# Moving the output-projection weights and neighbouring overlays in SBUF, with a small spacer tensor ahead of them

A Trainium2 kernel in raw Bass, reviewed for correctness before it was run.

## The reference

~~~python
import math
import jax, jax.numpy as jnp
from jax import lax
import numpy as np
D_MODEL = 1024
BATCH = 1
SEQ = 2048
DEPTH = 1
DEC_BATCH = 8
DEC_SEQ = 8
PAST_LEN = 16384
PAGE_SIZE = 128
N_MEM = 256
MIX_WIDTH = 2 * D_MODEL
ML_WIDTH = D_MODEL
ML_HEADS = 4
ML_HEAD_DIM = ML_WIDTH // ML_HEADS
CONV_CH = D_MODEL // 2
CONV_K = 3
XA_WIDTH = D_MODEL // 2
XA_HEADS = 4
XA_HEAD_DIM = XA_WIDTH // XA_HEADS
CHUNK = 64
EPS = 1e-6
IN_SIZES = [ML_WIDTH] * 5 + [ML_HEADS, ML_HEADS] + [CONV_CH] * 4 + [XA_WIDTH] * 2
IN_COLS = sum(IN_SIZES)
kernel_name = "hybrid_mlstm_shortconv_memxattn_step"
def rms_norm(x, g):
    xf = x.astype(jnp.float32)
    r = lax.rsqrt(jnp.mean(xf * xf, axis=-1, keepdims=True) + EPS)
    return (xf * r).astype(x.dtype) * g
def split_in(p):
    idx = [int(c) for c in np.cumsum(IN_SIZES)[:-1]]
    return jnp.split(p, idx, axis=-1)
def mlstm_chunkwise(q, k, v, i_pre, logf, C0, n0, m0):
    out_dtype = q.dtype
    f32 = jnp.float32
    B, T, H, d = q.shape
    L = math.gcd(T, CHUNK)
    nc = T // L
    def to_chunks(a):
        a = a.astype(f32).reshape((B, nc, L) + a.shape[2:])
        return jnp.moveaxis(a, 1, 0)
    xs = tuple(to_chunks(a) for a in (q, k, v, i_pre, logf))
    causal = jnp.tril(jnp.ones((L, L), dtype=bool))
    def step(carry, inp):
        C, n, m = carry
        qb, kb, vb, ib, fb = inp
        F = jnp.moveaxis(jnp.cumsum(fb, axis=1), 1, 2)
        ig = jnp.moveaxis(ib, 1, 2)
        Dm = ig[:, :, None, :] + F[:, :, :, None] - F[:, :, None, :]
        Dm = jnp.where(causal, Dm, -jnp.inf)
        inter = m[:, :, None] + F
        m_t = jnp.maximum(inter, jnp.max(Dm, axis=-1))
        S = jnp.einsum('bthd,bshd->bhts', qb, kb) * jnp.exp(Dm - m_t[..., None])
        w_inter = jnp.exp(inter - m_t)
        num = (w_inter[..., None] * jnp.einsum('bthd,bhde->bhte', qb, C)
               + jnp.einsum('bhts,bshe->bhte', S, vb))
        den = w_inter * jnp.einsum('bthd,bhd->bht', qb, n) + jnp.sum(S, axis=-1)
        h = num / jnp.maximum(jnp.abs(den), jnp.exp(-m_t))[..., None]
        m_new = m_t[:, :, -1]
        F_L = F[:, :, -1]
        w_C = jnp.exp(m + F_L - m_new)
        w_s = jnp.exp(ig + F_L[..., None] - F - m_new[..., None])
        C_new = w_C[..., None, None] * C + jnp.einsum('bhs,bshd,bshe->bhde', w_s, kb, vb)
        n_new = w_C[..., None] * n + jnp.einsum('bhs,bshd->bhd', w_s, kb)
        return (C_new, n_new, m_new), jnp.moveaxis(h, 1, 2)
    (C, n, m), hs = lax.scan(step, (C0.astype(f32), n0.astype(f32), m0.astype(f32)), xs)
    h = jnp.moveaxis(hs, 0, 1).reshape(B, T, H, d)
    return (h.astype(out_dtype), C.astype(out_dtype), n.astype(out_dtype), m.astype(out_dtype))
def memory_kv(mem, g_mem, w_mem_kv):
    B = mem.shape[0]
    kv = rms_norm(mem, g_mem) @ w_mem_kv
    mk, mv = jnp.split(kv, 2, axis=-1)
    return (mk.reshape(B, N_MEM, XA_HEADS, XA_HEAD_DIM), mv.reshape(B, N_MEM, XA_HEADS, XA_HEAD_DIM))
def hybrid_layer(x, mem_k, mem_v, C0, n0, m0, conv0,
                 g_norm, w_in, b_if, g_head, conv_w, conv_b, w_out):
    B, T, _ = x.shape
    xn = rms_norm(x, g_norm)
    proj = xn @ w_in
    (q, k, v, o_pre, z_ml, i_pre, f_pre,
     b_g, c_g, xc, z_cv, q_x, z_x) = split_in(proj)
    heads = lambda a: a.reshape(B, T, ML_HEADS, ML_HEAD_DIM)
    i_pre = i_pre + b_if[:ML_HEADS]
    logf = jax.nn.log_sigmoid(f_pre + b_if[ML_HEADS:])
    h, C, n, m = mlstm_chunkwise(heads(q), heads(k) * (ML_HEAD_DIM ** -0.5), heads(v),
                                 i_pre, logf, C0, n0, m0)
    h = jax.nn.sigmoid(heads(o_pre)) * h
    h = rms_norm(h, g_head.reshape(ML_HEADS, ML_HEAD_DIM))
    y_ml = h.reshape(B, T, ML_WIDTH) * jax.nn.silu(z_ml)
    u = c_g * xc
    ext = jnp.concatenate([conv0.astype(u.dtype), u], axis=1)
    yc = conv_b + sum(conv_w[j] * ext[:, j:j + T] for j in range(CONV_K))
    y_cv = b_g * yc * jax.nn.silu(z_cv)
    conv_new = ext[:, T:]
    qx = q_x.reshape(B, T, XA_HEADS, XA_HEAD_DIM)
    s = jnp.einsum('bthd,bshd->bhts', qx, mem_k).astype(jnp.float32) * (XA_HEAD_DIM ** -0.5)
    p = jax.nn.softmax(s, axis=-1).astype(x.dtype)
    y_xa = jnp.einsum('bhts,bshd->bthd', p, mem_v).reshape(B, T, XA_WIDTH) * jax.nn.silu(z_x)
    y = jnp.concatenate([y_ml, y_cv, y_xa], axis=-1) @ w_out
    return (x + y, C, n, m, conv_new)
def setup_inputs(seed: int = 0) -> dict:
    key = jax.random.key(seed)
    ks = jax.random.split(key, 20)
    nrm = jax.random.normal
    f32 = jnp.float32
    x_prompt = nrm(ks[0], (BATCH, SEQ, D_MODEL), f32)
    x_sample = nrm(ks[1], (DEC_BATCH, DEC_SEQ, D_MODEL), f32)
    state_mlstm_C = 0.05 * nrm(ks[2], (DEPTH, DEC_BATCH, ML_HEADS, ML_HEAD_DIM, ML_HEAD_DIM), f32)
    state_mlstm_n = 0.5 * nrm(ks[3], (DEPTH, DEC_BATCH, ML_HEADS, ML_HEAD_DIM), f32)
    state_mlstm_m = jax.random.uniform(ks[4], (DEPTH, DEC_BATCH, ML_HEADS), f32, 0.0, 4.0)
    state_conv = 0.5 * nrm(ks[5], (DEPTH, DEC_BATCH, CONV_K - 1, CONV_CH), f32)
    cache_mem_k = nrm(ks[6], (DEPTH, DEC_BATCH, N_MEM, XA_HEADS, XA_HEAD_DIM), f32)
    cache_mem_v = nrm(ks[7], (DEPTH, DEC_BATCH, N_MEM, XA_HEADS, XA_HEAD_DIM), f32)
    mem_prompt = nrm(ks[8], (BATCH, N_MEM, D_MODEL), f32)
    g_norm = 1.0 + 0.05 * nrm(ks[9], (DEPTH, D_MODEL), f32)
    w_in = nrm(ks[10], (DEPTH, D_MODEL, IN_COLS), f32) * D_MODEL ** -0.5
    forget_bias = jnp.tile(jnp.linspace(3.0, 6.0, ML_HEADS, dtype=f32), (DEPTH, 1))
    b_if = jnp.concatenate([0.1 * nrm(ks[11], (DEPTH, ML_HEADS), f32),
                            forget_bias + 0.1 * nrm(ks[12], (DEPTH, ML_HEADS), f32)], axis=-1)
    g_head = 1.0 + 0.05 * nrm(ks[13], (DEPTH, ML_WIDTH), f32)
    conv_w = nrm(ks[14], (DEPTH, CONV_K, CONV_CH), f32) * CONV_K ** -0.5
    conv_b = 0.02 * nrm(ks[15], (DEPTH, CONV_CH), f32)
    g_mem = 1.0 + 0.05 * nrm(ks[16], (DEPTH, D_MODEL), f32)
    w_mem_kv = nrm(ks[17], (DEPTH, D_MODEL, 2 * XA_WIDTH), f32) * D_MODEL ** -0.5
    w_out = nrm(ks[18], (DEPTH, MIX_WIDTH, D_MODEL), f32) * MIX_WIDTH ** -0.5
    g_final = 1.0 + 0.05 * nrm(ks[19], (D_MODEL,), f32)
    return {"x_prompt": x_prompt, "x_sample": x_sample,
            "state_mlstm_C": state_mlstm_C, "state_mlstm_n": state_mlstm_n,
            "state_mlstm_m": state_mlstm_m, "state_conv": state_conv,
            "cache_mem_k": cache_mem_k, "cache_mem_v": cache_mem_v,
            "mem_prompt": mem_prompt,
            "g_norm": g_norm, "w_in": w_in, "b_if": b_if, "g_head": g_head,
            "conv_w": conv_w, "conv_b": conv_b, "g_mem": g_mem, "w_mem_kv": w_mem_kv,
            "w_out": w_out, "g_final": g_final}
def reference(x_prompt, x_sample, state_mlstm_C, state_mlstm_n, state_mlstm_m, state_conv,
              cache_mem_k, cache_mem_v, mem_prompt,
              g_norm, w_in, b_if, g_head, conv_w, conv_b, g_mem, w_mem_kv, w_out, g_final):
    Bp = x_prompt.shape[0]
    dt = x_prompt.dtype
    hp, hs = x_prompt, x_sample
    Cp_l, np_l, mp_l, cvp_l, mkp_l, mvp_l = [], [], [], [], [], []
    Cs_l, ns_l, ms_l, cvs_l = [], [], [], []
    for l in range(DEPTH):
        lw = (g_norm[l], w_in[l], b_if[l], g_head[l], conv_w[l], conv_b[l], w_out[l])
        mk_p, mv_p = memory_kv(mem_prompt, g_mem[l], w_mem_kv[l])
        C0 = jnp.zeros((Bp, ML_HEADS, ML_HEAD_DIM, ML_HEAD_DIM), dt)
        n0 = jnp.zeros((Bp, ML_HEADS, ML_HEAD_DIM), dt)
        m0 = jnp.zeros((Bp, ML_HEADS), dt)
        cv0 = jnp.zeros((Bp, CONV_K - 1, CONV_CH), dt)
        hp, Cp, np_, mp, cvp = hybrid_layer(hp, mk_p, mv_p, C0, n0, m0, cv0, *lw)
        hs, Cs, ns, ms, cvs = hybrid_layer(hs, cache_mem_k[l], cache_mem_v[l],
                                           state_mlstm_C[l], state_mlstm_n[l],
                                           state_mlstm_m[l], state_conv[l], *lw)
        Cp_l.append(Cp); np_l.append(np_); mp_l.append(mp); cvp_l.append(cvp)
        mkp_l.append(mk_p); mvp_l.append(mv_p)
        Cs_l.append(Cs); ns_l.append(ns); ms_l.append(ms); cvs_l.append(cvs)
    y_prompt = rms_norm(hp, g_final)
    y_sample = rms_norm(hs, g_final)
    return (y_prompt, y_sample,
            jnp.stack(Cp_l), jnp.stack(np_l), jnp.stack(mp_l), jnp.stack(cvp_l),
            jnp.stack(mkp_l), jnp.stack(mvp_l),
            jnp.stack(Cs_l), jnp.stack(ns_l), jnp.stack(ms_l), jnp.stack(cvs_l))
_drawn_inputs = setup_inputs
def setup_inputs(seed=0):
    import zlib
    import numpy as np
    out = dict(_drawn_inputs(seed))
    spreads = {}
    factors = {'g_head': 2.912, 'conv_b': 8.0, 'cache_mem_k': 3.737, 'cache_mem_v': 2.917}
    for name, (base, spread) in spreads.items():
        noise = np.random.default_rng([zlib.crc32(name.encode()), seed]).standard_normal(out[name].shape)
        drawn = base * np.exp(spread * noise) if base else spread * noise
        out[name] = __import__('jax').numpy.asarray(drawn.astype(out[name].dtype))
    for name, factor in factors.items():
        out[name] = (out[name] * factor).astype(out[name].dtype)
    return out
~~~

## The kernel before

This version passed the check below.

Parts that the change does not touch are left out, as marked.

~~~python
from contextlib import ExitStack
import concourse.bass as bass
from concourse import mybir
F32 = mybir.dt.float32
F32R = mybir.dt.float32r
ALU = mybir.AluOpType
ACT = mybir.ActivationFunctionType
AX = mybir.AxisListType
P = 128
D = 1024
KD = D // P
T = 2048
DB, DT = 8, 8
TS = DB * DT
TT = T + TS
NT = T // P
H = 4
HD = 256
XD = 128
CC = 512
NM = 256
EPS = 1e-6
MASKED = -1e30
XA_SCALE = XD ** -0.5
K_SCALE = HD ** -0.5
COL_QK, COL_TM, COL_IF, COL_CV = 0, 2048, 5120, 5128
COL_XA = COL_CV + 4 * CC
KM = 8
SQ = 32
WORK_PARTS = [(0, 1024), (1024, 1536), (1536, 2048)]
class Semaphores:
    def __init__(self, nc, stage):
        self.nc, self.made, self.stage = nc, {}, stage
    def __getitem__(self, name):
        if name not in self.made:
            self.made[name] = self.nc.alloc_semaphore(f"{name}_{self.stage}")
        return self.made[name]
def wait(eng, sem, value):
    if isinstance(value, int) and value <= 0:
        return
    eng.wait_ge(sem, value)
def layer(nc, x_prompt, x_sample, st_C, st_n, st_m, st_conv, mem_k, mem_v, mem_prompt,
          g_norm, w_in, b_if, g_head, conv_w, conv_b, g_mem, w_mem_kv, w_out, g_final,
          y_prompt, y_sample, C_prompt, n_prompt, m_prompt, conv_prompt, mk_prompt, mv_prompt,
          C_sample, n_sample, m_sample, conv_sample):
    ctx = ExitStack()
    with ctx:
        S, X, M = (Semaphores(nc, stage) for stage in ("proj", "attend", "recur"))
        ctx.enter_context(nc.allow_non_contiguous_dma(reason="small states and gates change their layout"))
        def dram(name, shape):
            return nc.dram_tensor(name, shape, F32, kind="Internal").ap()
        def sb(c, name, shape, dt=F32, side="left"):
            return c.enter_context(nc.sbuf_tensor(name, shape, dt, side=side))
        w = dict(
            qk=dram("scr_qk", (16, P, TT)), xa=dram("scr_xa", (8, P, TT)), vo=dram("scr_vo", (16, P, TS)), vob=dram("scr_vob", (3, T // SQ, SQ, SQ, SQ)), z=dram("scr_z", (8, P, TT)),
            yc=dram("scr_yc", (4, P, TT)), acc=dram("scr_acc", (TT, D)),
            gate=dram("scr_gate", (16, TT)), negr=dram("scr_negr", (H, TT)),
            a=dram("scr_a", (H, TT)), g=dram("scr_g", (H, TT)), ws=dram("scr_ws", (H, TT)),
            em=dram("scr_em", (H, TT)), last=dram("scr_last", (2, H * NT)), mprev=dram("scr_mprev", (H * NT,)),
            mkT=dram("scr_mkT", (P, H, NM)),
            wc=dram("scr_wc", (H * NT + H * DB,)))
        bank = [ctx.enter_context(nc.psum_tensor(f"bank{i}", [P, 512], F32)) for i in range(8)]
        ident = sb(ctx, "ident", [P, P])
        columns = gate_columns(lambda *a: sb(ctx, *a))
        def overlay(at, name, shape, dt=F32):
            with ExitStack() as c:
                if at:
                    sb(c, "to_" + name, [P, at // 4])
                return sb(c, name, shape, dt)
        last_y = overlay(0, "last_y", [P, 2, KM, P], F32R)
        raw = sb(ctx, "raw", [P, KD, 512])
        work = sb(ctx, "work", [P, 2112])
        xf = overlay(0, "xf", [P, 7, 4, HALF])
        wide = overlay(0, "m_wide", [P, 8 * D])
        syhl = overlay(4 * D, "m_s_y", [P, 2, 8, TS], F32R)
        convw = sb(ctx, "convw", [P, 2, 4, D], F32R)
        yh, yl = (overlay(137216 + 4 * D * i, name, [P, KM, P], F32R) for i, name in enumerate(("out_yh", "out_yl")))
        block = ctx.enter_context(nc.Block())
        with ExitStack() as c01:
            wstage = sb(c01, "wstage", [P, D])
            spare = sb(c01, "spare", [P, 640])
            xh = sb(c01, "xh", [P, 7, 4, HALF], F32R)
            with ExitStack() as c:
                sb(c, "xl_front", [P, 28 * HALF - (SLOTS + 2) * D])
                rows = sb(c, "rows", [P, SLOTS, D])
                gm, junk = sb(c, "gm", [P, D]), sb(c, "junk", [P, D])
            xl = sb(c01, "xl", [P, 7, 4, HALF], F32R)
            with ExitStack() as c:
                project(nc, block, S, X, lambda *a: sb(c, *a), bank, ident, w, xf, convw, wstage, xh, xl, rows, gm, junk, raw, work, yh, yl,
                        columns, x_prompt, x_sample, g_norm, mem_prompt, g_mem, w_mem_kv, mk_prompt, mv_prompt, w_in, w_out, b_if,
                        g_head, conv_w, conv_b, st_conv, st_m, conv_prompt, conv_sample, m_prompt, m_sample)
        area = sb(ctx, "area", [P, AREA])
        nT = sb(ctx, "nT", [P, 2, DB * H])
        mask, smask = sb(ctx, "mask", [P, P]), sb(ctx, "smask", [P, 4 * DT])
        kv = overlay(0, "s_kv", [P, 16, D])
        wmh, wml = sb(ctx, "wm_h", [P, KM, D], F32R), sb(ctx, "wm_l", [P, KM, D], F32R)
        late_w = tuple(overlay(4 * 4 * D * i, name, [P, 4, D], F32R) for i, name in enumerate(("x_wx_h", "x_wx_l")))
        res = overlay(46176, "x_res", [P, 2, D])
        attend(nc, block, S, X, overlay, bank, w, ident, raw, work, convw, area, nT, mask, smask, kv, late_w, res, yh, yl, wmh, wml,
               work[:, 2104:2112], mem_k, mem_v, mv_prompt, w_out, x_prompt, x_sample, st_n)
        recur(nc, block, X, M, overlay, bank, w, ident, raw, last_y, work, wide, syhl, area, nT, mask, smask, columns, late_w, res, yh, yl,
              wmh, wml, g_final, st_C, C_prompt, n_prompt, C_sample, n_sample, y_prompt, y_sample)
def gate_columns(sb):
    return dict(gc=sb("gc", [P, H, NT]), wsc=sb("wsc", [P, H, NT]), emc=sb("emc", [P, H, NT]), wcb=sb("wcb", [P, H * NT]),
                sg=sb("sg", [P, 3, 2, H]))
def qk_tiles(raw):
    return raw.ap().rearrange("p k n -> p (k n)").rearrange("p (s f t) -> p s f t", s=2, f=16)
def late_weights(raw):
    return raw.ap().rearrange("p (k a) n -> p k (a n)", a=2)
def tile_rows(ap, t):
    return ap[t * P:(t + 1) * P, :]
def row_bcast(v, n):
    return v.partition_broadcast(n)
HALF = 352
PASS = 2 * HALF
PASSES = TT // PASS
ROW_TILES = [[(PASS * s + max(0, P * i - 64 * (s == 1)), 64 if i == (5, 0, 5)[s] else P) for i in range(6)]
             for s in range(PASSES)]
PRODUCTS = ("A11 B11", "S1 T1", "S2 T2", "A12 B21", "S3 T3", "S4 B22", "A22 T4")
A11, S1, S2, A12, S3, S4, A22 = range(7)
HOME = {(0, 0): A11, (0, 1): A12, (1, 0): S3, (1, 1): A22}
def pieces(s, tile):
    a, n = ROW_TILES[s][tile]
    at = a - PASS * s
    out = []
    for half in range(2):
        lo, hi = max(at, HALF * half), min(at + n, HALF * (half + 1))
        if lo < hi:
            out.append((half, lo - HALF * half, hi - lo, lo - at))
    return out
def x_rows(x_prompt, x_sample, s, tile):
    a, n = ROW_TILES[s][tile]
    return x_prompt[0, a:a + n, :] if a < T else x_sample.rearrange("b t d -> (b t) d")
NR = 8
SLOTS = 7
WARM = 30
ORDER = [("v", 0), ("gate", 0), ("v", 1), ("u", 0), ("qk", 0), ("cv", 0), ("qk", 1), ("u", 1), ("qk", 2), ("cv", 1),
         ("qk", 3), ("u", 2), ("qk", 4), ("cv", 2), ("qk", 5), ("u", 3), ("qk", 6), ("cv", 3), ("qk", 7), ("z", 0),
         ("v", 2), ("z", 1), ("v", 3), ("z", 2), ("o", 0), ("z", 3), ("o", 1), ("zx", 0), ("o", 2), ("zx", 1),
         ("o", 3), ("qx", 0), ("qx", 1)]
PAIRS = [job for job in ORDER if job[0] != "gate"]
UNITS_A_PASS = len(ORDER)
JOBS = [(s, kind, i) for s in range(PASSES) for kind, i in ORDER]
FIRST_COLUMN = {"qk": COL_QK, "v": COL_TM, "o": COL_TM + D, "z": COL_TM + 2 * D, "qx": COL_XA, "zx": COL_XA + 512}
LOADS, SQUARES, NORMS, BACKS, SUMS = 3, 4, 5, 6, 27
EVERY = 4
def raw_pairs(raw):
    return raw.ap().rearrange("p k n -> p (k n)").rearrange("p (r k n) -> p r k n", r=2, k=KD)
def pair_weights(w_in, kind, i):
    rows = w_in[0].rearrange("(k p) n -> p k n", p=P)
    if kind in ("u", "cv"):
        first, second = {"u": (1, 2), "cv": (0, 3)}[kind]
        return [(slice(P * j, P * (j + 1)), rows[:, :, COL_CV + a * CC + P * i:COL_CV + a * CC + P * (i + 1)])
                for j, a in enumerate((first, second))]
    at = FIRST_COLUMN[kind] + 2 * P * i
    return [(slice(0, 2 * P), rows[:, :, at:at + 2 * P])]
class Chain:
    def __init__(self, eng, sem, base=0):
        self.eng, self.sem, self.base, self.n = eng, sem, base, 0
    def step(self, instruction):
        instruction.then_inc(self.sem, 1)
        self.n += 1
    def sync(self):
        wait(self.eng, self.sem, self.base + self.n)
class Counts:
    def __init__(self):
        blocks = pairs = convs = 0
        last = [0] * 7
        loads, stores = [0, 0], [[0, 0], [0, 0]]
        posts = [0, 0]
        self.block, self.pair, self.free, self.loaded, self.stored, self.posted, self.convs = [], [], [], [], [], [], []
        for s, kind, i in JOBS:
            n = 0 if kind == "gate" else 7
# ... lines 174 to 182 left out
            if kind == "gate":
                self.loaded.append(None)
                self.stored.append(None)
                self.posted.append(tuple(posts))
                continue
            loads[p] += 16 * len(pair_weights_count(kind))
            self.loaded.append(loads[p])
            self.stored.append([list(x) for x in stores][p])
            for n in stored_rows(kind):
                stores[p][n] += 16 * store_parts(s, kind, i)
            self.posted.append(tuple(posts))
            if kind in ("z", "zx"):
                posts[0] += 2
# ... lines 196 to 208 left out
COUNTS = Counts()
def project(nc, block, S, X, sb, bank, ident, w, xf, convw, wstage, xh, xl, rows, gmem, junk, raw, work, yh, yl, columns, x_prompt, x_sample,
# ... lines 211 to 254 left out
    N = len(JOBS)
    G = 2 * UNITS_A_PASS + 1
    CN = COUNTS
    LAST_U = JOBS.index((PASSES - 1, "u", 3))
# ... lines 259 to 555 left out
    def _(pe):
# ... lines 557 to 565 left out
        def gates(q):
# ... lines 567 to 571 left out
            for k in range(4):
                for j, (at, x) in enumerate(((0, A11), (4, A12), (0, S1), (KD, A22))):
                    m = pe.matmul(bank[6][32 * j:32 * j + 32, 0:HALF], gate_weights[:, 8 * (at + k):8 * (at + k) + 32],
                                  xf[:, x, k, :], start=(k == 0), stop=(k == 3), skip_group_check=True)
# ... lines 576 to 586 left out
        def turn_columns(q):
# ... lines 588 to 592 left out
            pe.wait_ge(S["gate_evacuated"], PASSES)
            for n, tile in enumerate((gi, gw, gt)):
                m = pe.transpose(bank[6][:, n * R96:(n + 1) * R96], tile[:, :], ident[:R96, :R96])
            for j in range(4):
                for n, tile in enumerate((gi, gw, gt)):
                    m = pe.matmul(bank[7][32 * j:32 * j + DT, 8 * n:8 * n + 8], tile[:, 0:DT],
                                  ident[:R96, H * NT:R96].rearrange("p (h i j) -> p j i h", h=H, i=2)[:, j], start=True,
# ... lines 600 to 687 left out
    def _(act):
# ... lines 689 to 751 left out
        def gate_chain(q):
# ... lines 753 to 763 left out
            if at == 24:
                act.wait_ge(S["columns_turned"], 1)
                for n, name in enumerate(("gc", "wsc", "emc")):
                    act.activation(columns[name][:, :, :], bank[6][:, n * R96:n * R96 + H * NT].rearrange("p (h c) -> p h c", h=H),
                                   ACT.Copy).then_inc(S["columns_made"], 1)
# ... lines 769 to 1121 left out
        first_low(3)
        w_low(0, 3)
        combine_rows(S3)
        first_low(4)
        w_low(0, 4)
        combine_rows(S4)
        first_low(5)
        w_low(0, 5)
        first_low(6)
        w_low(0, 6)
        dve.wait_ge(S["graw_loaded"], 16)
        dve.wait_ge(S["gall_zero"], 1)
        dve.tensor_tensor(gd[:, :, :], graw[:, 4:8, :], graw[:, 0:4, :], ALU.subtract).then_inc(S["gd_ready"], 1)
        def next_stage(q, i):
            if q != N - 1:
                return
            if i == 2:
                dve.wait_ge(X["cv_high"], 1)
                dve.tensor_tensor(yl[:, 0:4, :], yc0, yh[:, 0:4, :].bitcast(F32), ALU.subtract).then_inc(X["cv_split"], 1)
            if i == 3:
                for n in range(2):
                    dve.wait_ge(X["scores_summed"], n + 1)
                    ch.step(dve.tensor_reduce(mx0[:, 2 * n:2 * n + 2], bank[n].ap().rearrange("p (h s) -> p h s", h=2),
                                              AX.X, ALU.max))
                ch.sync()
                dve.tensor_scalar(nb0[:, :], mx0[:, :], -XA_SCALE, None, ALU.mult).then_inc(X["nb_ready"], 1)
            if i == 5:
                dve.wait_ge(X["exp_ready"], 4)
                ch.step(dve.reciprocal(rsum0[:, :], sums0[:, :]))
                ch.sync()
                for g in range(4):
                    dve.tensor_scalar(pr0[:, g, :], pr0[:, g, :], rsum0[:, g:g + 1], None, ALU.mult).then_inc(X["p_ready"], 1)
        for q in range(N):
            for i in range(7):
                evacuate(q, i)
                next_stage(q, i)
                post(q - 1, i)
                gate_chain(q, i)
                if i == 0:
                    conv_weight(q)
                if i == 3:
                    back(q)
                if i == 4:
                    norm(q)
                w_low(*next_block(q, i))
                x_low(q + 1, i)
        for i in range(7):
            post(N - 1, i)
TILES = NT + 1
SAMPLE_JOBS = {7: 0, 11: 1}
AREA = 8200
def tile_slots(area):
    br = [area[:, at:at + 1024].rearrange("p (a h t) -> p a h t", a=2, h=H) for at in (0, 4096)]
    vo = area[:, 1024:3072].rearrange("p (n x) -> p n x", n=2)
    z = area[:, 3072:4096].rearrange("p (f t) -> p f t", f=8)
    v1 = [area[:, at:at + 1028].rearrange("p (h e) -> p h e", h=H) for at in (5120, 6148)]
    return br, vo, z, v1, area[:, 7176:8200]
def load_gates(sp, w, br, t, sem):
    c = slice(t * P, (t + 1) * P)
    sp.dma_start(br[t % 2][:, 0, :, :], w["negr"][:, c].partition_broadcast(P)).then_inc(sem, 16)
    sp.dma_start(br[t % 2][:, 1, :, :], w["a"][:, c].partition_broadcast(P)).then_inc(sem, 16)
def load_squares(sp, w, n, tile, t, sem):
    g = P // SQ
    sp.dma_start(tile, w["vob"][n, g * t:g * (t + 1)].rearrange("g i b j -> (g i) (b j)")).then_inc(sem, 16)
def load_rows(sp, w, name, tile, t, sem):
    sp.dma_start(tile, w[name][:, :, t * P:(t + 1) * P].rearrange("f p t -> p f t")).then_inc(sem, 16)
def attend(nc, block, before, S, overlay, bank, w, ident, raw, work, convw, area, nT, mask, smask, kv, late_w, res, yh, yl, wmh, wml, gh,
           mem_k, mem_v, mv_prompt, w_out, x_prompt, x_sample, st_n):
    KT = kv[:, 0:DB, :].rearrange("p b (h s) -> p b h s", h=H)
    V = kv[:, DB:2 * DB, :].rearrange("p b (a d) -> p b a d", a=2)
    ksq = raw.ap().rearrange("p (b a) d -> p b (a d)", a=2)
    late_h, late_l = late_w
    conv_h, conv_l = convw[:, 0], convw[:, 1]
    wxh, wxl = ([*(c[:, k, :] for k in range(4)), *(a[:, k, :] for k in range(4))]
                for c, a in ((conv_h, late_h), (conv_l, late_l)))
    nrow = overlay(32768, "x_nrow", [DB * H, HD])
    wst_other = overlay(33792, "x_wst", [P, D])
    def four(ap):
        return ap.rearrange("p (h t) -> p h t", h=4)
    mkT, xq0, yc0 = (four(work[:, a:b]) for a, b in WORK_PARTS)
    pr = four(area[:, 0:1024])
    pT = area[:, 1024:2048].rearrange("p (h s t) -> p h s t", h=H, s=2)
    mv = area[:, 2048:3072].rearrange("p (s e) -> p s e", s=2)
    xq = (xq0, four(area[:, 3072:3584]))
    xz = (four(area[:, 3584:4096]), four(area[:, 4096:4608]))
    yc = (yc0, four(area[:, 4608:5120]))
    xst = four(area[:, 5120:5632])
    pvs = four(area[:, 5632:6144])
    sxa = area[:, 6144:6656].rearrange("p (f t) -> p f t", f=8)
    sy = four(area[:, 6656:6912])
    wst = (area[:, 6912:7936], wst_other[:, :])
    br, vo, z, _, _ = tile_slots(area)
    mx, nb, sums, rsum = (work[:, 2048 + H * i:2048 + H * (i + 1)] for i in range(4))
    OUT, SCORE, TURN, PV, SPARE = (6, 7), (0, 1), (2, 3), 4, 5
    jobs = []
    for t in range(NT):
        if t in SAMPLE_JOBS:
            jobs.append(("s", SAMPLE_JOBS[t]))
        jobs.append(("t", t))
    at = {job: n for n, job in enumerate(jobs)}
    s_at = [at["s", 0], at["s", 1]]
    def due(t):
        if t + 1 >= NT:
            return []
        return list(range(at["t", t] + 1, at["t", t + 1] + 1))
    WM_FIRST = 10
    x_rows = x_prompt[0]
    x_smp = x_sample.rearrange("b t d -> (b t) d")
    LAST = COUNTS.block[-1]
    def width(t):
        return P if t < NT else TS
    def cols(t):
        return slice(t * P, t * P + width(t))
    @block.sync
    def _(sp):
        def load_q(t):
            if 0 < t < NT:
                wait(sp, S["scores_summed"], 2 * at["t", t - 2] + 2 if t >= 2 else 0)
                sp.dma_start(xq[t % 2][:, :, :], w["xa"][0:H, :, cols(t)].rearrange("f p t -> p f t")).then_inc(S[f"xq_loaded{t % 2}"], 16)
        def load_z(t):
            if t < NT:
                wait(sp, S["xa_gated"], t - 1)
                sp.dma_start(xz[t % 2], w["xa"][H:2 * H, :, cols(t)].rearrange("f p t -> p f t")).then_inc(S[f"xz_loaded{t % 2}"], 16)
        def load_c(t):
            if 0 < t < TILES:
                wait(sp, S["cv_split"], t - 1)
                sp.dma_start(yc[t % 2][:, :, 0:width(t)], w["yc"][:, :, cols(t)].rearrange("f p t -> p f t")).then_inc(S[f"yc_loaded{t % 2}"], 16)
        def load_x(t):
            if t < TILES:
                wait(sp, S[f"acc_stored{t % 2}"], 16 * (t // 2))
                src = tile_rows(x_rows, t) if t < NT else x_smp
                sp.dma_start(res[0:width(t), t % 2, :], src).then_inc(S[f"x_loaded{t % 2}"], 16)
        def store(t):
            sp.wait_ge(S["res_added"], 2 * t + 2)
            done = S["last_sums_stored"] if t >= NT - 1 else S[f"acc_stored{t % 2}"]
            sp.dma_start(w["acc"][t * P:t * P + width(t), :], res[0:width(t), t % 2, :]).then_inc(done, 16)
        sp.wait_ge(before["product"], LAST + 7)
        sp.dma_start(mv[:, :, :], mv_prompt[0, 0].rearrange("(a s) h d -> s a (h d)", s=P)).then_inc(S["values_loaded"], 16)
        load_z(0)
        load_q(2)
        load_c(1)
        load_x(0)
        load_z(1)
        load_x(1)
        sp.wait_ge(before["late_stored"], 32)
        sp.dma_start(nrow[:, :], st_n[0].rearrange("b h d -> (b h) d")).then_inc(S["s_n_loaded"], 16)
        for t in range(TILES):
            load_q(t + 3)
            load_z(t + 2)
            load_c(t + 2)
            for n in range(2):
                k = 2 * (t - WM_FIRST) + n
# ... lines 1274 to 1316 left out
    def _(pe):
# ... lines 1318 to 1376 left out
        def turn_n():
            pe.wait_ge(S["s_n_loaded"], 16)
            for d in range(2):
                m = pe.transpose(bank[SPARE][:, d * DB * H:(d + 1) * DB * H], nrow[:, d * P:(d + 1) * P],
                                 ident[:DB * H, :DB * H])
            m.then_inc(S["s_n_turned"], 1)
# ... lines 1383 to 1520 left out
    def _(dve):
# ... lines 1522 to 1576 left out
        def add(t):
            r = slice(0, width(t))
            dve.wait_ge(S[f"x_loaded{t % 2}"], 16 * (t // 2 + 1))
            for n in range(2):
                c = slice(512 * n, 512 * (n + 1))
                dve.wait_ge(S["out_summed"], 2 * t + n + 1)
                dve.tensor_tensor(res[r, t % 2, c], res[r, t % 2, c], bank[OUT[n]][r, :], ALU.add).then_inc(S["res_added"], 1)
        dve.wait_ge(before["out_pool"], len(PAIRS) * PASSES)
        dve.wait_ge(before["out_dve"], 3 * len(PAIRS) * PASSES)
        for p in range(2):
            for n in range(2):
                dve.wait_ge(before[f"stored{p}{n}"], COUNTS.stores[p][n] - (16 if p == COUNTS.pair[-1] % 2 else 0))
        wx_low(4)
        wx_low(5)
        wx_low(6)
        largest(1)
        wx_low(7)
        normalise(1)
        for t in range(TILES):
            if t and len(due(t - 1)) < 2:
                add(t - 1)
            if t < NT:
                gate(t)
            else:
                dve.wait_ge(S["cleared"], 1)
            xa_low(t)
            for n in range(2):
                wm_low(2 * (t - WM_FIRST - 1) + n)
            turn_keys(t - 2)
            conv_low(t + 1)
            todo = due(t)
            for n in todo:
                largest(n + 1)
                normalise(n + 1)
                if jobs[n][0] == "s":
                    gate_samples(jobs[n][1])
                    add(t)
    @block.gpsimd
    def _(pool):
        pool.wait_ge(S["out_summed"], 2)
        pool.wait_ge(S["res_added"], 2)
        pool.wait_ge(S["wm_high"], 1)
        pool.wait_ge(S["acc_stored0"], 16)
        for b in range(4):
            pool.wait_ge(S[f"s_K_loaded{b}"], 64 * 2)
        for a in range(2):
            pool.wait_ge(S[f"s_V_loaded{a}"], 16 * 4)
        cleared = S["cleared"]
        nc.clear_and_free_semaphores(list(before.made.values()))
        pool.drain().then_inc(cleared, 1)
UNITS = 8
def front_of(t):
    return t // 2 if t % 2 == 0 and t // 2 < UNITS else None
def back_of(t):
    return t // 2 if t > 0 and t % 2 == 1 and t // 2 < UNITS else None
def recur(nc, block, before, S, overlay, bank, w, ident, raw, last_y, work, wide, syhl, area, nT, mask, smask, columns, late_w, res, yh, yl,
          wmh, wml, g_final, st_C, C_prompt, n_prompt, C_sample, n_sample, y_prompt, y_sample):
    HE = HD + 1
    SG = 4 * DT
    ACC = 3
    UNIT_LOADS = 12
    SQUARES_FROM = 2
    qk = qk_tiles(raw)
    gc, wsc, emc, wcb = (columns[x] for x in ("gc", "wsc", "emc", "wcb"))
    br, vo, z, v1, th0 = tile_slots(area)
    th = [th0, wide[:, 0:1024]]
    qs = wide[:, 1024:2048].rearrange("p (f t) -> p f t", f=8)
    kw = [a.rearrange("p (h d) -> p h d", h=H) for a in (wide[:, 2048:3072], overlay(22560, "m_kw1", [P, D])[:, :])]
    kb = overlay(18464, "m_kb", [P, D])
    C = wide[:, 3072:5128].rearrange("p (h d e) -> p h d e", h=H, d=2)
    sC = (wide[:, 5128:7184].rearrange("p (b d e) -> p b d e", b=4, d=2), overlay(0, "m_s_C", [P, 4, 2, HE]))
    sq, sz, sbr = (wide[:, at:at + 128].rearrange("p (r d x) -> p r d x", r=2, d=2) for at in (7184, 7312, 7440))
    snm, sW, ssw = (wide[:, at:at + SG] for at in (7568, 7600, 7632))
    sqs = wide[:, 7664:7728].rearrange("p (d x) -> p d x", d=2)
    swcb = wide[:, 7728:7760].rearrange("p (h b) -> p h b", h=H)
    svo_wide, svo_last = wide[:, 7760:8144], overlay(35072, "m_s_vo", [P, P])
    svo = [*(svo_wide[:, a * P:(a + 1) * P] for a in range(3)), svo_last[:, :]]
    nm, sw = (work[:, i * H * P:(i + 1) * H * P].rearrange("p (h t) -> p h t", h=H) for i in range(2))
    sy = work[:, 1024:1536].rearrange("p (f t) -> p f t", f=8)
    nrow = work[0:DB * H, 1536:1792]
    skw = work[:, 1792:2048].rearrange("p (d x) -> p d x", d=2)
    oss, oms, osl = work[:, 2064:2081], work[:, 2081:2098], work[:, 2098:2100]
    so, gf = overlay(8224, "m_s_o", [P, 2, HD]), overlay(10272, "m_gf", [P, D])
    acc = (overlay(46176, "m_acc0", [P, D]), overlay(50272, "m_acc1", [P, D]), overlay(14368, "m_acc2", [P, D]))
    few = overlay(32768, "m_few", [P, 64])
    half, den, rden, ssq, msq, rinv, coef = (few[:, H * i:H * (i + 1)] for i in range(7))
    sden, srden, sssq, smsq, srinv, scoef = (few[:, 28 + i:29 + i] for i in range(6))
    ones_of, ors = few[:, 34:38], few[:, 38:38 + TILES]
    skp = overlay(33024, "m_s_kp", [P, 2, 2, P])
    sv = overlay(35584, "m_s_v", [P, 2, HE])
    sgc, swsc, semc = (columns["sg"][:, n] for n in range(3))
    syh, syl = syhl[:, 0], syhl[:, 1]
    late_h, late_l = late_w
    LAST_X = 2 * TILES
    OUT, SPARE, DC = (6, 7), 5, (0, 5)
    def width(t):
        return P if t < NT else TS
    def unit(u):
        return u // 4, u % 4
    def split_y(t):
        return (last_y[:, 0], last_y[:, 1]) if t == NT - 1 else (yh[:, :, :], yl[:, :, :])
    def updates_before(t):
        return 8 * t + units_before(t)
    def units_before(t):
        return sum(back_of(x) is not None for x in range(t))
    def unit_loads(u):
        if u == 0:
            return S["first_unit_loaded"], 16 * UNIT_LOADS
        return S[f"unit_loaded{u % 2}"], 16 * UNIT_LOADS * ((u + 1) // 2)
    def load_unit(dma, u, states=True, rest=True):
        if u >= UNITS:
            return
        (i, h), p = unit(u), u % 2
        c, cs = slice(T + SG * i, T + SG * (i + 1)), slice(SG * i, SG * (i + 1))
        sem = unit_loads(u)[0]
        wait(dma, S[f"s_stored{p}"], 32 * (u // 2))
        wait(dma, S["s_y_turned"], u - 1)
        wait(dma, S["s_vo_turned"], u)
        for d in range(2 if states else 0):
            at = slice(d * P, (d + 1) * P)
            dma.dma_start(sC[p][:, :, d, 0:HD], st_C[0, 4 * i:4 * i + 4, h, at, :].rearrange("b p e -> p b e")).then_inc(sem, 16)
        if not rest:
            return
        for a in range(4):
            dma.dma_start(svo[a].rearrange("p (j x) -> p j x", j=4)[:, :, 0:DT],
                         w["vo"][8 * (a // 2) + 2 * h + a % 2, :, cs].rearrange("p (j t) -> p j t", j=4)).then_inc(sem, 16)
        for d in range(2):
            dma.dma_start(skp[:, p, d, :].rearrange("p (j x) -> p j x", j=4)[:, :, 0:DT],
                         w["qk"][8 + 2 * h + d, :, c].rearrange("p (j t) -> p j t", j=4)).then_inc(sem, 16)
        dma.dma_start(sq[:, p, :, :], w["qk"][2 * h:2 * h + 2, :, c].rearrange("f p t -> p f t")).then_inc(sem, 16)
        dma.dma_start(sbr[:, p, 0, :], w["negr"][h:h + 1, c].partition_broadcast(P)).then_inc(sem, 16)
        dma.dma_start(sbr[:, p, 1, :], w["a"][h:h + 1, c].partition_broadcast(P)).then_inc(sem, 16)
        dma.dma_start(sz[:, p, :, :], w["z"][2 * h:2 * h + 2, :, c].rearrange("f p t -> p f t")).then_inc(sem, 16)
    @block.sync
    def _(sp):
        def early(t):
            if t >= NT:
                return
            p, c = t % 2, slice(t * P, (t + 1) * P)
            if t >= 2:
                sp.wait_ge(S["st_summed"], t - 1)
                wait(sp, S["qs_ready"], 4 * (t - 2))
                sp.dma_start(qk[:, p, :, :], w["qk"][:, :, c].rearrange("f p t -> p f t")).then_inc(S[f"qk_loaded{p}"], 16)
                sp.wait_ge(S["nm_ready"], t - 1)
            if t >= 2:
                load_gates(sp, w, br, t, S[f"br_loaded{p}"])
        def values(t):
            if 0 < t < NT:
                sp.wait_ge(S["v_ready"], 2 * t)
                load_squares(sp, w, 0, vo[:, 0, :], t, S["v_loaded"])
        def out_gates(t):
            if 0 < t < NT:
                sp.wait_ge(S["o_turned"], t)
                load_squares(sp, w, 1, vo[:, 1, :], t, S["o_loaded"])
        def key_squares(t):
            if SQUARES_FROM <= t < NT:
                wait(sp, S["keys_turned"], t - SQUARES_FROM)
                load_squares(sp, w, 2, kb[:, :], t, S["kb_loaded"])
        def gates(t):
# ... lines 1736 to 1738 left out
        def residual(s):
            if s < TILES:
                p, t = s % ACC, s
                wait(sp, S[f"y_stored{p}"], 16 * (s // ACC))
                sp.dma_start(acc[p][0:width(t), :], w["acc"][t * P:t * P + width(t), :]).then_inc(S[f"acc_loaded{p}"], 16)
        def store_unit(u):
            (i, h), p = unit(u), u % 2
# ... lines 1746 to 1764 left out
        sp.wait_ge(before["res_added"], LAST_X)
        sp.dma_start(w["acc"][T:TT, :], res[0:TS, 0, :]).then_inc(before["last_sums_stored"], 16)
        sp.wait_ge(before["acc_stored0"], 16 * 8)
        sp.wait_ge(before["acc_stored1"], 16 * 7)
# ... lines 1769 to 1787 left out
        sp.wait_ge(S["s_n_out"], 1)
        sp.dma_start(n_sample[0].rearrange("b h d -> (b h) d"), nrow[:, :]).then_inc(S["state_stored"], 16)
        sp.wait_ge(S["state_stored"], 48)
        sp.wait_ge(S["s_stored0"], 32 * 4)
# ... lines 1792 to 2060 left out
    def _(act):
# ... lines 2062 to 2090 left out
        def out_square(s):
            r = slice(0, width(s))
            act.wait_ge(S["res_added"], 2 * s + 2)
            wait(act, S["out_squared"], s)
            act.activation(th[1 - s % 2][r, :], acc[s % ACC][r, :], ACT.Square, accum_out=oss[r, s:s + 1]).then_inc(S["out_squared"], 1)
        def gates(t):
            if t >= NT:
# ... lines 2098 to 2122 left out
        def store(s):
            t = s
            act.wait_ge(S["out_ready"], s + 1)
            dst = tile_rows(y_prompt[0], t) if t < NT else y_sample.rearrange("b t d -> (b t) d")
            act.dma_start(dst, acc[s % ACC][0:width(t), :]).then_inc(S[f"y_stored{s % ACC}"], 16)
        def unit_front(u):
            (i, h), p = unit(u), u % 2
# ... lines 2130 to 2171 left out
        act.wait_ge(S["s_n_back"], 1)
        act.activation(nrow[:, :], bank[SPARE][:DB * H, 0:HD], ACT.Copy).then_inc(S["s_n_out"], 1)
        store(NT - 2)
        out_square(NT - 1)
        store(NT - 1)
        for n in range(2):
            act.wait_ge(S["res_added"], 2 * NT + n + 1)
            to = (oss[0:TS, NT:TILES], osl[0:TS, 0:1])[n]
            act.activation(th[0][0:TS, 512 * n:512 * (n + 1)], acc[NT % ACC][0:TS, 512 * n:512 * (n + 1)], ACT.Square,
                           accum_out=to).then_inc(S["last_squared"], 1)
        for n in range(2):
            act.wait_ge(S["out_ready"], NT + n + 1)
            act.dma_start(y_sample.rearrange("b t d -> (b t) d")[:, 512 * n:512 * (n + 1)],
                          acc[NT % ACC][0:TS, 512 * n:512 * (n + 1)]).then_inc(S[f"y_stored{NT % ACC}"], 16)
        for p in range(ACC):
            act.wait_ge(S[f"y_stored{p}"], 16 * (len(range(p, TILES, ACC)) + (p == NT % ACC)))
    @block.vector
    def _(dve):
# ... lines 2190 to 2206 left out
        def last_add(n):
            dve.wait_ge(before["x_loaded0"], 16 * (NT // 2 + 1))
            dve.wait_ge(before["out_summed"], LAST_X - 1 + n)
            c = slice(512 * n, 512 * (n + 1))
            dve.tensor_tensor(res[0:TS, 0, c], res[0:TS, 0, c], bank[OUT[n]][0:TS, :], ALU.add).then_inc(before["res_added"], 1)
        def score_weights(t):
            if t >= NT:
# ... lines 2214 to 2219 left out
        def add(s, halves=(0, 1)):
            r = slice(0, width(s))
            dve.wait_ge(S[f"acc_loaded{s % ACC}"], 16 * (s // ACC + 1))
            for n in halves:
                c = slice(512 * n, 512 * (n + 1))
                dve.wait_ge(S["out_summed"], 2 * s + n + 1)
                dve.tensor_tensor(acc[s % ACC][r, c], acc[s % ACC][r, c], bank[OUT[n]][r, :], ALU.add).then_inc(S["res_added"], 1)
        def final_norm(s):
            r = slice(0, width(s))
            if s == 0:
                dve.wait_ge(S["gf_loaded"], 16)
            dve.wait_ge(S["out_rstd"], s + 1)
            dve.scalar_tensor_tensor(acc[s % ACC][r, :], acc[s % ACC][r, :], ors[r, s:s + 1], gf[r, :],
                                     ALU.mult, ALU.mult).then_inc(S["out_ready"], 1)
        def y_gate(t):
# ... lines 2235 to 2413 left out
        for n in range(2):
            c = slice(512 * n, 512 * (n + 1))
            dve.scalar_tensor_tensor(acc[NT % ACC][0:TS, c], acc[NT % ACC][0:TS, c], ors[0:TS, NT:TILES], gf[0:TS, c], ALU.mult,
                                     ALU.mult).then_inc(S["out_ready"], 1)
_INS = ["x_prompt", "x_sample", "state_mlstm_C", "state_mlstm_n", "state_mlstm_m", "state_conv", "cache_mem_k",
        "cache_mem_v", "mem_prompt", "g_norm", "w_in", "b_if", "g_head", "conv_w", "conv_b", "g_mem", "w_mem_kv",
        "w_out", "g_final"]
_OUTS = [(1, T, D), (DB, DT, D), (1, 1, H, HD, HD), (1, 1, H, HD), (1, 1, H), (1, 1, 2, CC), (1, 1, NM, H, XD),
         (1, 1, NM, H, XD), (1, DB, H, HD, HD), (1, DB, H, HD), (1, DB, H), (1, DB, 2, CC)]
def kernel(**inputs):
# ... lines 2424 to 2428 left out
    args = [nc.dram_tensor(n, a.shape, F32, kind="ExternalInput").ap() for n, a in arrays.items()]
    args += [nc.dram_tensor(f"out_{i}", s, F32, kind="ExternalOutput").ap() for i, s in enumerate(_OUTS)]
    layer(nc, *args)
    r = run_bass_kernel_spmd(nc, [arrays], core_ids=[0])
    return tuple(r.results[0][f"out_{i}"] for i in range(len(_OUTS)))
~~~

## The change

The change places a 32-byte tensor `shift` after the masks, so that `kv`, `wmh` and `wml` start 32 bytes later. It also moves the late weight pair a further 64 bytes, giving the matmul weights a different address alignment. `nrow` and `wst_other` follow the late weights. `res`, `acc0` and `acc1` get a smaller relative offset, so that they stay right behind `yl`, whose address is fixed. No instruction, semaphore or loop is altered.

~~~diff
--- before.py
+++ after.py
@@ -91,12 +91,13 @@
                         g_head, conv_w, conv_b, st_conv, st_m, conv_prompt, conv_sample, m_prompt, m_sample)
         area = sb(ctx, "area", [P, AREA])
         nT = sb(ctx, "nT", [P, 2, DB * H])
         mask, smask = sb(ctx, "mask", [P, P]), sb(ctx, "smask", [P, 4 * DT])
+        sb(ctx, "shift", [P, 8])
         kv = overlay(0, "s_kv", [P, 16, D])
         wmh, wml = sb(ctx, "wm_h", [P, KM, D], F32R), sb(ctx, "wm_l", [P, KM, D], F32R)
-        late_w = tuple(overlay(4 * 4 * D * i, name, [P, 4, D], F32R) for i, name in enumerate(("x_wx_h", "x_wx_l")))
-        res = overlay(46176, "x_res", [P, 2, D])
+        late_w = tuple(overlay(4 * 4 * D * i + 64, name, [P, 4, D], F32R) for i, name in enumerate(("x_wx_h", "x_wx_l")))
+        res = overlay(46144, "x_res", [P, 2, D])
         attend(nc, block, S, X, overlay, bank, w, ident, raw, work, convw, area, nT, mask, smask, kv, late_w, res, yh, yl, wmh, wml,
                work[:, 2104:2112], mem_k, mem_v, mv_prompt, w_out, x_prompt, x_sample, st_n)
         recur(nc, block, X, M, overlay, bank, w, ident, raw, last_y, work, wide, syhl, area, nT, mask, smask, columns, late_w, res, yh, yl,
               wmh, wml, g_final, st_C, C_prompt, n_prompt, C_sample, n_sample, y_prompt, y_sample)
@@ -1193,10 +1194,10 @@
     late_h, late_l = late_w
     conv_h, conv_l = convw[:, 0], convw[:, 1]
     wxh, wxl = ([*(c[:, k, :] for k in range(4)), *(a[:, k, :] for k in range(4))]
                 for c, a in ((conv_h, late_h), (conv_l, late_l)))
-    nrow = overlay(32768, "x_nrow", [DB * H, HD])
-    wst_other = overlay(33792, "x_wst", [P, D])
+    nrow = overlay(32832, "x_nrow", [DB * H, HD])
+    wst_other = overlay(33856, "x_wst", [P, D])
     def four(ap):
         return ap.rearrange("p (h t) -> p h t", h=4)
     mkT, xq0, yc0 = (four(work[:, a:b]) for a, b in WORK_PARTS)
     pr = four(area[:, 0:1024])
@@ -1656,9 +1657,9 @@
     nrow = work[0:DB * H, 1536:1792]
     skw = work[:, 1792:2048].rearrange("p (d x) -> p d x", d=2)
     oss, oms, osl = work[:, 2064:2081], work[:, 2081:2098], work[:, 2098:2100]
     so, gf = overlay(8224, "m_s_o", [P, 2, HD]), overlay(10272, "m_gf", [P, D])
-    acc = (overlay(46176, "m_acc0", [P, D]), overlay(50272, "m_acc1", [P, D]), overlay(14368, "m_acc2", [P, D]))
+    acc = (overlay(46144, "m_acc0", [P, D]), overlay(50240, "m_acc1", [P, D]), overlay(14368, "m_acc2", [P, D]))
     few = overlay(32768, "m_few", [P, 64])
     half, den, rden, ssq, msq, rinv, coef = (few[:, H * i:H * (i + 1)] for i in range(7))
     sden, srden, sssq, smsq, srinv, scoef = (few[:, 28 + i:29 + i] for i in range(6))
     ones_of, ors = few[:, 34:38], few[:, 38:38 + TILES]
~~~

## The check

The check is the build for the chip, then a run in the instruction-level simulator with its race detector on. The run must end, and the outputs must be finite and agree with the reference within bounds. The ways it can end:

A. it passes
B. a data race: two accesses to the same memory (SBUF, PSUM or DRAM) that nothing orders, a PSUM bank conflict among them
C. a semaphore race: a wait that different increments can meet, or an increment or clear that is not ordered with a wait and can change what the wait sees
D. deadlock or hang: instructions wait on each other for ever, whether the build finds the cycle, the simulator stops, or the run times out
E. NaN or inf turns up in an output or on the way
F. wrong values: finite, but they differ from the reference by more than the check allows
G. a read of memory that was never written or still holds another tile's data, or an access out of bounds
H. the build refuses the kernel: no space, an operand or instruction that the hardware rules do not allow, or a check of the builder such as low-precision accumulation
I. the chip stops the program with an error

## The review, before the run

Only addresses change, so the questions are what now shares bytes and whether the existing waits order the new sharers. Let V be the address after `convw`, and L the base of the late overlays.

**Base arithmetic.** `area` 32800 + `nT` 256 + `mask` 512 + `smask` 128 = 33696. Adding `wmh` and `wml` (65536) gives old L = V+99232. With `shift` (8 floats, 32 bytes), new L = V+99264. `yh` and `yl` are placed earlier and stay at V+137216 to V+145408, which is now L+37952 to L+46144.

**Attend overlays, relative to new L.**
- `late_h` is 64–16448 and `late_l` is 16448–32832.
- `nrow` is 32832–33856 and `wst_other` is 33856–37952. It ends exactly where `yh` starts, so the old 96-byte gap is fully used with no overlap.
- `res` is 46144–54336 and starts exactly where `yl` ends. `acc0` (46144) and `acc1` (50240) still match its two halves.

**Capacity.** The top stays at V+153600, with V = 59232, so it is 212832 bytes. That is inside the roughly 208 KiB that the Trainium skill's SBUF page gives as usable. All addresses remain multiples of 4.

**`kv` against `wmh`/`wml`.** `shift` is allocated before the `kv` overlay, so `kv` still covers exactly the two weight tensors. No wait needs to change.

**Recur overlays against late weights.** These were not edited.
- `sC[1]`, `gf`, `acc2`, `kb` and `kw[1]` already overlapped the late weights. They meet the same four-row pieces or fewer.
- `so` (8224–10272) now also touches the last 32 bytes of `late_h` piece 1. It already touched piece 2.
- `skp`, `svo_last` and `sv` end at 37640, below `yh`, and overlap only `nrow` and `wst_other`, as before.

**Least trusted place: `few = overlay(32768, "m_few", [P, 64])`.** It used to start where `late_l` ended. Now 32768–32832 belongs to both. Those 64 bytes are `half`, `den`, `rden` and `ssq` on one side, and columns 1008–1023 of `late_l[:, 3]` (`wxl[7]`) on the other. `ones_of`, `ors` and the sample scalars start at float 28 and lie outside.

The reader is the PE projection of the last (sample) tile in the half `n == 1`. If DVE wrote `half` for tile 0 before that matmul, this would be a race or would corrupt `y_sample`.

Two orderings argue for safety:
- If these statistics consume tile 0's numerator, as their names suggest, they follow PE work. PE completes matmuls in program order.
- `last_add` waits `before["out_summed"], LAST_X - 1 + n`, so after `last_add(1)` every read of `late_l` has finished. SP's visible top-level code waits `before["res_added"], LAST_X` before the sums are stored, which suggests that `last_add` runs early in recur.

Recur also receives `late_w`, so the last projection may run inside tile 0. Its order against the first `half` write is in omitted code. This remains the main risk.

**Second doubt: project's tiles.** `late_l` now ends 96 bytes further in absolute terms, at V+132096. Those bytes were formerly `nrow`, whose load waits `before["late_stored"], 32`. DVE's `wx_low` calls wait `out_pool`, `out_dve` and `stored`, less 16 on the last pair's parity. If the last staging tile lay in V+132000 to V+132096, `wx_low(7)` would have to be ordered after its store. Two staging rows of 704 floats take 5632 bytes. They do not fit between V+132000 and `yh` (5216 bytes), but a tile that starts lower could still reach into these bytes.

**Unchanged.** Semaphore counts, PSUM banks, shapes, dtypes and numerics are the same. `shift` is never read, so its unwritten contents do not matter.

A 0.60, B 0.26, C 0.01, D 0.01, E 0.02, F 0.07, G 0.01, H 0.02, I 0.00

Forecast: A

## The result

The version failed with a data race.

~~~text
RaceCondition: Single-core race (core 0)
READ(x_wx_l) without proper synchronization with prior op WRITE(m_few) which is Activation instruction #1438, but this READ is only synchronized with Activation instructions through #1433.
Prior Instruction I-25167 : ACT Activation wait:S[t1_ready_recur]>=1 out=[dt.float32@m_wide_set:[[8192, 128], [1, 256]], dt.float32@m_few_set+12:[[64, 128], [1, 1]]] in=[dt.float32@area_set+7176:[[8200, 128], [1, 256]], 0, dt.float32@m_few_set+8:[[64, 128], [1, 1]], 0] func=ActivationFunctionType.Square  update:S[squares_ready_recur]++1
Current Instruction I-22755 :  PE Matmult out=[dt.float32@bank7_set:[[512, 128], [1, 512]]] in=[dt.float32r@x_wx_l_set+3584:[[4096, 128], [1, 512]], dt.float32r@out_yh_set+896:[[1024, 128], [1, 128]]] start_tensor_calc=False stop_tensor_calc=False tile_size=(128, 128) tile_position=(0, 0) 
~~~

## The repair

A later version passed the same check. Against the failing version:

~~~diff
--- before.py
+++ after.py
@@ -1644,33 +1644,33 @@
     qs = wide[:, 1024:2048].rearrange("p (f t) -> p f t", f=8)
     kw = [a.rearrange("p (h d) -> p h d", h=H) for a in (wide[:, 2048:3072], overlay(22560, "m_kw1", [P, D])[:, :])]
     kb = overlay(18464, "m_kb", [P, D])
     C = wide[:, 3072:5128].rearrange("p (h d e) -> p h d e", h=H, d=2)
     sC = (wide[:, 5128:7184].rearrange("p (b d e) -> p b d e", b=4, d=2), overlay(0, "m_s_C", [P, 4, 2, HE]))
     sq, sz, sbr = (wide[:, at:at + 128].rearrange("p (r d x) -> p r d x", r=2, d=2) for at in (7184, 7312, 7440))
     snm, sW, ssw = (wide[:, at:at + SG] for at in (7568, 7600, 7632))
     sqs = wide[:, 7664:7728].rearrange("p (d x) -> p d x", d=2)
     swcb = wide[:, 7728:7760].rearrange("p (h b) -> p h b", h=H)
-    svo_wide, svo_last = wide[:, 7760:8144], overlay(35072, "m_s_vo", [P, P])
+    svo_wide, svo_last = wide[:, 7760:8144], overlay(35136, "m_s_vo", [P, P])
     svo = [*(svo_wide[:, a * P:(a + 1) * P] for a in range(3)), svo_last[:, :]]
     nm, sw = (work[:, i * H * P:(i + 1) * H * P].rearrange("p (h t) -> p h t", h=H) for i in range(2))
     sy = work[:, 1024:1536].rearrange("p (f t) -> p f t", f=8)
     nrow = work[0:DB * H, 1536:1792]
     skw = work[:, 1792:2048].rearrange("p (d x) -> p d x", d=2)
     oss, oms, osl = work[:, 2064:2081], work[:, 2081:2098], work[:, 2098:2100]
     so, gf = overlay(8224, "m_s_o", [P, 2, HD]), overlay(10272, "m_gf", [P, D])
     acc = (overlay(46144, "m_acc0", [P, D]), overlay(50240, "m_acc1", [P, D]), overlay(14368, "m_acc2", [P, D]))
-    few = overlay(32768, "m_few", [P, 64])
+    few = overlay(32832, "m_few", [P, 64])
     half, den, rden, ssq, msq, rinv, coef = (few[:, H * i:H * (i + 1)] for i in range(7))
     sden, srden, sssq, smsq, srinv, scoef = (few[:, 28 + i:29 + i] for i in range(6))
     ones_of, ors = few[:, 34:38], few[:, 38:38 + TILES]
-    skp = overlay(33024, "m_s_kp", [P, 2, 2, P])
-    sv = overlay(35584, "m_s_v", [P, 2, HE])
+    skp = overlay(33088, "m_s_kp", [P, 2, 2, P])
+    sv = overlay(35648, "m_s_v", [P, 2, HE])
     sgc, swsc, semc = (columns["sg"][:, n] for n in range(3))
     syh, syl = syhl[:, 0], syhl[:, 1]
     late_h, late_l = late_w
     LAST_X = 2 * TILES
     OUT, SPARE, DC = (6, 7), 5, (0, 5)
     def width(t):
         return P if t < NT else TS
     def unit(u):
         return u // 4, u % 4
~~~

## Which parts matter

Each of these was run through the same check:

- only the part of the repair at lines 1653 to 1653 (from `svo_wide, svo_last = wide[:, 7760:8144], overlay(35072, "m_s_vo", [P, `) of the failing version: failed with a data race, as before
- only the part of the repair at lines 1662 to 1662 (from `few = overlay(32768, "m_few", [P, 64])`) of the failing version: read memory that it had not written, or went out of bounds ("RuntimeError: Attempt to read data for sbuf tensor m_s_kp (id: 103) accessed memory that's potentially conflicting with /   - m_few (line 53, ")
- only the part of the repair at lines 1666 to 1667 (from `skp = overlay(33024, "m_s_kp", [P, 2, 2, P])`) of the failing version: failed with a data race ("RaceCondition: Single-core race (core 0) / WRITE(m_s_vo) without proper synchronization with prior op WRITE(m_s_kp) which is DVE instruction #1476, but this WRITE is only synchronized with DVE instructions through #1471. / Prior Instruction I-25883 : DVE Memset out=[dt.float32@m_s_kp_set:[[512, 128], [1, 512]]] mode=Const constant=0  update:S[s_padded_recur]++1")
- the repair without its part at lines 1653 to 1653 (from `svo_wide, svo_last = wide[:, 7760:8144], overlay(35072, "m_s_vo", [P, `) of the failing version: failed with a data race ("RaceCondition: Single-core race (core 0) / WRITE(m_s_vo) without proper synchronization with prior op WRITE(m_s_kp) which is DVE instruction #1476, but this WRITE is only synchronized with DVE instructions through #1471. / Prior Instruction I-25883 : DVE Memset out=[dt.float32@m_s_kp_set:[[512, 128], [1, 512]]] mode=Const constant=0  update:S[s_padded_recur]++1")
- the repair without its part at lines 1662 to 1662 (from `few = overlay(32768, "m_few", [P, 64])`) of the failing version: failed with a data race, as before
- the repair without its part at lines 1666 to 1667 (from `skp = overlay(33024, "m_s_kp", [P, 2, 2, P])`) of the failing version: read memory that it had not written, or went out of bounds ("RuntimeError: Attempt to read data for sbuf tensor m_s_kp (id: 103) accessed memory that's potentially conflicting with /   - m_few (line 53, ")

## Why

**The overlap.** The `overlay` tensors here are all placed from one base, so their offsets can be compared directly.

- Before the change `x_wx_l` covered bytes 16384 to 32768, and `few = overlay(32768, "m_few", [P, 64])` began exactly at its end.
- The change makes the pair `overlay(4 * 4 * D * i + 64, ...)`, so `x_wx_l` covers 16448 to 32832.
- `nrow` used to begin at 32768 too and was moved to 32832. `few` was not moved, so bytes 32768 to 32832 now belong to both `x_wx_l` and `m_few`.

**The message.** The write is `m_few_set+12`, one float at byte 32768 + 48 = 32816. That is `few[:, 12]`, the first element of `ssq`, and its input scale `m_few_set+8` is the first element of `rden`. Inside `x_wx_l` the byte is float (32816 − 16448) / 4 = 4092, which is `late_l[:, 3, 1020]`.

The matmul reads floats 3584 to 4095 of `x_wx_l`, that is `late_l[:, 3, 512:1024]`, against `yh[:, 7, :]`. It accumulates into bank 7, the second output half. So it reads the float that ACT wrote.

The one wait printed on ACT's Square is for `t1_ready_recur` to reach 1. The matmul is synchronised with ACT through #1433, and the write is #1438. The write is the prior operation in the simulated run, so nothing orders the two and the weights had already been overwritten when PE read them. With disjoint tensors no such wait was needed.

**The repair.** Moving `few` to 32832 puts it at the new end of `x_wx_l`. Without this part the run fails with the race as before.

The other moves make room, each by 64 bytes:

- `few` now ends at 33088, while `skp` stood at 33024. With the `few` part alone the simulator reports `m_s_kp` conflicting with `m_few`. The repair without lines 1666 to 1667 fails the same way.
- `skp` moved to 33088 ends at 35136, while `svo_last` stood at 35072. The repair without line 1653 fails with a race between `m_s_vo` and the memset of `m_s_kp`. The run of lines 1666 to 1667 alone fails the same way.
- `svo_last` moved to 35136 ends at 35648, which is the new start of `sv`. `sv` was tested only together with `skp`, so its need rests on this arithmetic.

`sv` then ends at 37704, below `yh` at 37952. All parts are needed. They cure the fault by restoring disjoint bytes; no wait is added or removed.

**Not involved.** `shift`, the moves of `res`, `acc0` and `acc1`, and the moved `x_nrow` and `x_wst` are left unchanged by the repair, and the repaired version passes. So is `so`, which overlaps the late weights.

**Not settled.** The message does not name the tile whose projection read the weights. `add` in `attend` stops at tile 15, and `last_add` in `recur` waits for `out_summed` 33 and 34. That points to the sample tile, although the matmul takes 128 columns of `yh`. It is also not shown whether writes of `half`, `den` and `rden` into the same 64 bytes raced as well.

## On a chip

It would do harm on a chip: if ACT's write lands first, as it did in the simulated run, the matmul takes a row statistic in place of a low-order weight and at least column 1020 of that tile's projection comes out wrong, which the final norm carries into the rest of each row. The Trainium skill's "Trainium Architecture — The Big Picture" page says that engines run in parallel, synchronise only through semaphores, and that unsynchronised access to the same memory is a real hazard; the addresses come from the code and the tool message. The size of the output error is not run.

## The review in hindsight

The review found the faulty line, the exact 64 bytes and the right piece, `wxl[7]`, and called it the main risk. It gave B 0.26 and forecast A all the same.

The step that was given too much weight is "If these statistics consume tile 0's numerator, as their names suggest, they follow PE work. PE completes matmuls in program order." As an argument for safety, this assumes that the last projection stands before tile 0's numerator matmuls in PE's program, which no quoted line showed; the review itself noted that the order lay in omitted code. The second argument, from `last_add` and SP's wait, shows when reads of `late_l` have ended. It orders DVE's writes of `few` if they come after `last_add` in DVE's program, and ACT's if ACT waits on such DVE work; no quoted line shows either. The review listed `ssq` among the sharers but spelled out the race only for a DVE write of `half`; the reported write is ACT's into `ssq`.

PE's order is in lines left out, and missing it there is no error. The visible code already leaned towards a race, though. `recur` unpacks `late_h, late_l = late_w`. The last `add` in `attend`'s DVE loop is `add(15)`, and tile 16's sums are awaited by `last_add` in `recur`. So `late_l` plausibly stays live while `recur` runs. `few` had also been placed flush against the end of `late_l`, and of the tensors at 32768 only `nrow` was moved. A new overlap with no quoted wait between its sharers should have carried the forecast.

The other doubts, about capacity and the staging tiles under `late_l`, did not come true: the repaired version keeps those addresses and passes.

## What to carry to other kernels

When a hand-placed buffer moves, list every tensor whose offset was derived from its old end, in every stage that uses the region, and compare start and end bytes again. Tensors that were flush may depend on being disjoint and have no wait between them, so treat an overlap of a few bytes as a fault until a line is found that makes the later tensor's first write wait for the earlier tensor's last use. When one of them is shifted, carry the shift along the packed chain: here moving `few` alone only pushed the overlap on to `skp`, and moving `skp` pushed it on to `svo_last`.
